# A change to a kernel

A Trainium2 kernel in raw Bass. Each change is traced through the code before it is run; then its result is given, and at the end why.

## The inputs

From the reference program:

~~~python
D_MODEL = 1024
BATCH = 1
SEQ = 1024
DEPTH = 2
N_MIXERS = 3
EPS = 1e-6
D_FF = 4 * D_MODEL
MLSTM_HEADS = 4
MLSTM_DV = D_MODEL // MLSTM_HEADS
MLSTM_DQK = MLSTM_DV // 2
MLSTM_CHUNK = 128
GATE_SOFTCAP = 15.0
MLSTM_QK = MLSTM_HEADS * MLSTM_DQK
MLSTM_IN = 2 * MLSTM_QK + 2 * D_MODEL + 2 * MLSTM_HEADS
DIFF_HEADS = 8
DIFF_DH = D_MODEL // (2 * DIFF_HEADS)
DIFF_DV = 2 * DIFF_DH
Q_BLOCK = 128
ROPE_THETA = 10000.0
SSD_INNER = 2 * D_MODEL
SSD_HEADDIM = 64
SSD_HEADS = SSD_INNER // SSD_HEADDIM
SSD_GROUPS = 8
SSD_STATE = 128
SSD_CONV = 4
SSD_CHUNK = 128
SSD_BC = SSD_GROUPS * SSD_STATE
SSD_CONV_DIM = SSD_INNER + 2 * SSD_BC
SSD_IN = SSD_INNER + SSD_CONV_DIM + SSD_HEADS
kernel_name = 'hybrid_mlstm_diffattn_ssd_trunk'
~~~

The reference program's inputs, by name, type and shape:

~~~text
x: float32 [1, 1024, 1024]
ln_mix: float32 [2, 1024]
ln_mlp: float32 [2, 1024]
w_up: float32 [2, 1024, 4096]
w_down: float32 [2, 4096, 1024]
ln_f: float32 [1024]
mlstm_w_in: float32 [1, 1024, 3080]
mlstm_b_gate: float32 [1, 8]
mlstm_norm: float32 [1, 1024]
mlstm_w_out: float32 [1, 1024, 1024]
diff_w_in: float32 [1, 1024, 3072]
diff_lam: float32 [1, 4, 64]
diff_norm: float32 [1, 128]
diff_w_out: float32 [1, 1024, 1024]
ssd_w_in: float32 [0, 1024, 6176]
ssd_conv_w: float32 [0, 4, 4096]
ssd_conv_b: float32 [0, 4096]
ssd_dt_bias: float32 [0, 32]
ssd_A_log: float32 [0, 32]
ssd_D: float32 [0, 32]
ssd_norm: float32 [0, 2048]
ssd_w_out: float32 [0, 2048, 1024]
~~~

## The kernel

This version passes the check below. Parts that the changes do not touch are left out, as marked.

~~~python
import math
import concourse.bass as bass
from concourse import mybir
from contextlib import ExitStack
import numpy as np
D = 1024
S = 1024
P = 128
NT = D // P
HALF = S // 2
NB = S // P
DFF = 4 * D
MH = 4
MV = D // MH
# ... lines 15 to 43 left out
        self.engine, self.sem, self.base, self.n = engine, sem, 0, 0
# ... lines 45 to 52 left out
class Feed:
    def __init__(self, do, total):
        self.do, self.total, self.at = do, total, 0
    def __call__(self, n):
        end = min(self.at + n, self.total)
        self.do(self.at, end)
        self.at = end
def trunk(nc, x, ln_mix, ln_mlp, w_up, w_down, ln_f, m_w_in, m_b, m_norm, m_w_out,
# ... lines 61 to 79 left out
    UNITS = 8
    STAGES = 7
# ... lines 82 to 86 left out
    def half_stage(layer, unit, s, q):
        return 2 * STAGES * UNITS * layer + 2 * stage_of(unit, s) + q + 1
    def read_at(layer, unit, q):
        return 2 * (UNITS * layer + unit) + q + 1
# ... lines 91 to 118 left out
    def norm_at(e, half=1):
        return e + 1 + sum(e > by_halves or (e == by_halves and half == 1) for by_halves in (2, 4))
# ... lines 121 to 131 left out
    with ExitStack() as ctx:
        def sem(name):
            return ctx.enter_context(nc.semaphore(name))
        def sb(name, shape, dt=f32, stack=ctx):
            return stack.enter_context(nc.sbuf_tensor(name, shape, dt))
# ... lines 137 to 141 left out
        acc = sb("acc", [P, 2, HALF])
# ... lines 143 to 146 left out
        ident = sb("ident", [P, P])
# ... lines 148 to 154 left out
        rstd = sb("rstd", [P, NB])
# ... lines 156 to 164 left out
        with ExitStack() as s:
            fout = sb("fout", [P, NT, D], stack=s)
# ... lines 167 to 210 left out
        a11 = sb("a11", [P, 4, HALF])
# ... lines 212 to 215 left out
        RAW = {"a11": a11, "a12u": a12u, "a12d": a12d, "a21": a21, "a22u": a22u, "a22d": a22d, "s": s_blk}
# ... lines 217 to 229 left out
        sc, gate_in, rows = sq, relu, flat(acc[:, :, :])
# ... lines 231 to 236 left out
        g_li, g_nb = hnf[0:MH, 0:S], hnf[0:MH, S:2 * S]
        g_m = m_cur[0:MH, 0]
        g_out = m_cur[:, 1]
        gain = gains[:, 0:5 * NT].rearrange("p (e t) -> p e t", t=NT)
        ROW = [0, 2, 1, 3, 4]
# ... lines 242 to 245 left out
        dps = ctx.enter_context(nc.psum_tensor("dps", [P, 2, HALF], f32))
        aps = ctx.enter_context(nc.psum_tensor("aps", [P, 4, HALF], f32))
        mps = ctx.enter_context(nc.psum_tensor("mps", [P, 2, HALF], f32))
        def x_bank(q):
            return aps[:, 2 * q:2 * q + 2]
# ... lines 251 to 257 stand in the diff
        gate_ld = sem("gate_ld")
        x_ld = [sem(f"x_ld{d}") for d in range(NT)]
        w_ld = [sem("w_ld0"), sem("w_ld1")]
        w_split = sem("w_split")
        first_hi = sem("first_hi")
# ... lines 263 to 265 left out
        act_ready = sem("act_ready")
        emit_hi = sem("emit_hi")
        hid_ready = sem("hid_ready")
        raw_ld = {n: sem(f"{n}_ld") for n in ("a11", "a12u", "a12d", "a21", "a22u", "a22d")}
# ... lines 270 to 274 left out
        hs_done = sem("hs_done")
        p1_read, p2_read, p5_read, u2_read = sem("p1_read"), sem("p2_read"), sem("p5_read"), sem("u2_read")
# ... lines 277 to 283 left out
        rstd_ready, bc_done = sem("rstd_ready"), sem("bc_done")
# ... lines 285 to 300 left out
        first_swapped, first_rot = [sem("first_q_swapped"), sem("first_k_swapped")], sem("first_rot")
        vt_done, vt_ready = sem("vt_done"), sem("vt_ready")
        s_done, max_ready, exp_done = sem("s_done"), sem("max_ready"), sem("exp_done")
        comb_ready, t_done, t_out = sem("comb_ready"), sem("t_done"), sem("t_out")
        pv_done, o_out = sem("pv_done"), sem("o_out")
# ... lines 306 to 312 stand in the diff
        def _(sp):
            def load_panel(g, slot, src):
                if g is not None:
                    sp.wait_ge(w_split, g - 2)
                sp.dma_start(w_raw[:, slot], src).then_inc(w_ld[slot], 16)
# ... lines 318 to 320 left out
            def load_x(start, end):
                for d in range(start, end):
# ... lines 323 to 329 left out
            gcol0 = 2 * MH * MQ + 2 * D
# ... lines 331 to 341 left out
            def swap_first(j, half):
                cut = slice(half * HALF, (half + 1) * HALF)
# ... lines 344 to 347 left out
            def load_tables():
                sp.wait_ge(hs_done, half_stage(0, UNITS - 1, 4, 1))
# ... lines 350 to 367 left out
            def mixer_loads(layer):
                def six(i, first=False):
                    g = G_MIX[layer] + 6 * i
                    for p in range(6):
# ... lines 372 to 400 left out
                        if first and p == (1 if layer == 0 else 5):
                            sp.wait_ge(act_ready, 32 * layer + 16)
# ... lines 403 to 448 left out
            def load_b(layer, c, s):
                g = stage_of(2 * c, s)
                sp.wait_ge(hs_done, half_stage(layer, 0, g - 3, 1))
# ... lines 452 to 454 left out
            def a11_free(layer, unit):
                sp.wait_ge(a_added, added_at(layer, unit, "s2", 1))
                sp.wait_ge(a_ready, half_stage(layer, unit, 0, 1))
            def mlp_loads(layer):
# ... lines 459 to 471 left out
                sp.wait_ge(act_ready, 16 * (2 * layer + 2))
# ... lines 473 to 478 left out
                sp.wait_ge(a_ready, half_stage(layer, 0, 4, 1))
# ... lines 480 to 482 left out
                for c in range(4):
                    up, down = 2 * c, 2 * c + 1
                    if c > 0:
                        sp.wait_ge(a_ready, half_stage(layer, up - 1, 5, 1))
                        load_a("a22d", down_block(layer, c, 2, 2))
                        sp.wait_ge(a_ready, half_stage(layer, up - 1, 6, 1))
# ... lines 489 to 495 left out
                        sp.wait_ge(a_ready, half_stage(layer, up, 4, 1))
                        load_a("a21", down_block(layer, c, 2, 1))
                        load_b(layer, c, 6)
                    if c < 3:
                        sp.wait_ge(a_ready, half_stage(layer, up, 6, 1))
                        load_a("a22u", up_block(layer, c + 1, 2, 2))
                        sp.wait_ge(a_added, added_at(layer, up, "s4", 1))
                        sp.wait_ge(a_ready, half_stage(layer, up, 1, 1))
# ... lines 504 to 506 left out
                        sp.wait_ge(a_ready, half_stage(layer, down, 3, 1))
# ... lines 508 to 511 left out
                sp.wait_ge(a_ready, half_stage(layer, 6, 1, 1))
# ... lines 513 to 517 left out
            for n in range(NB):
                for j in range(2):
                    sp.wait_ge(f_out[j], n + 1)
                sp.dma_start(out_v[:, n], fout[:, n]).then_inc(out_st, 16)
            sp.wait_ge(out_st, 16 * NB)
        @block.gpsimd
        def _(pool):
            nc.gpsimd.memset(w_raw[:, 0], 0.0).then_inc(const_ok, 1)
            nc.gpsimd.memset(ident[:, :], 0.0).then_inc(pool_chain, 1)
# ... lines 527 to 540 left out
            def split(g, slot, use, first=False, piece=NT, free=None, to=None):
                hi, lo = (w_hi[:, slot], w_lo[:, slot]) if to is None else to
                pool.wait_ge(w_ld[slot], 16 * use)
                if not first:
                    pool.wait_ge(half_done, 2 * (g - 1) if free is None else free)
# ... lines 546 to 556 left out
            for n in range(2, 2 * NT):
# ... lines 558 to 560 left out
                nc.gpsimd.tensor_tensor(acc[:, n % 2], acc[:, n % 2], sq[:, n % 2], ALU.add).then_inc(x_added, 1)
# ... lines 562 to 633 left out
            def a_sums(layer, unit):
# ... lines 635 to 639 left out
                for q in range(2):
                    pool.wait_ge(a_ready, half_stage(layer, unit - 1, 4 if up else 5, q))
                    nc.gpsimd.tensor_tensor(half_of(s_blk, q), half_of(a21, q), half_of(RAW[a22], q),
                                            ALU.add).then_inc(a_added, 1)
                pool.wait_ge(raw_ld["a11"], loaded_at(layer, unit))
# ... lines 645 to 647 left out
                for q in range(2):
                    pool.wait_ge(a_ready, half_stage(layer, unit, s1_at, q))
# ... lines 650 to 652 left out
                for q in range(2):
                    pool.wait_ge(a_ready, half_stage(layer, unit, s2_at, q))
# ... lines 655 to 688 left out
        def _(pe):
            def half_panel(g, slot, half, hi, lo, ready=None, base=0, hooks={}, order=range(NT), taken=None, weights=None):
# ... lines 691 to 693 left out
                pe.wait_ge(evac, 2 * g + half - 1 if taken is None else taken)
# ... lines 695 to 724 left out
            def sum_squares(e, to=mps):
                pe.wait_ge(act_ready, 16 * (e + 1))
# ... lines 727 to 730 left out
            def broadcast_rstd(e, to=aps):
                pe.wait_ge(rstd_ready, norm_at(e))
# ... lines 733 to 737 left out
            def broadcast_half(e, half):
                pe.wait_ge(rstd_ready, norm_at(e, half))
# ... lines 740 to 744 left out
            def first_half_sums(e):
                pe.wait_ge(act_ready, 16 * e + 8)
                pe.wait_ge(p4_read, read_at(e // 2 - 1, UNITS - 1, 1))
                sum_half(0, aps[:, 3:4]).then_inc(ss_done, 1)
            def second_half_sums(e):
                pe.wait_ge(act_ready, 16 * (e + 1))
                sum_half(1).then_inc(ss_done, 1)
            def first_panels(g, e):
                half_panel(g, g % 2, 0, *one, act_ready, 16 * e, order=HIGH_FIRST)
                half_panel(g, g % 2, 1, *one, act_ready, 16 * e, order=HIGH_FIRST,
                           hooks={1: lambda: broadcast_half(e, 0), 5: lambda: second_half_sums(e)})
                half_panel(g + 1, (g + 1) % 2, 0, *one, hooks={2: lambda: broadcast_half(e, 1)})
# ... lines 757 to 766 left out
            def bank_free(layer, unit, s, q):
                n = UNITS * layer + unit
                if unit % 2 == 0:
                    if s == 0 and unit > 0:
                        pe.wait_ge(p4_read, read_at(layer, unit - 1, q))
                    elif s == 1 and unit > 0:
                        pe.wait_ge(p2_read, read_at(layer, unit - 1, q))
                    elif s == 1 and q == 1:
                        pe.wait_ge(bc_read, layer + 1)
                    elif s == 2:
                        pe.wait_ge(p2_read, read_at(layer, unit, q))
                    elif s == 3:
                        pe.wait_ge(p1_read, read_at(layer, unit, q))
                    elif s == 4:
                        pe.wait_ge(u2_read, read_at(layer, unit, q))
                    elif s == 5:
                        pe.wait_ge(p5_read, read_at(layer, unit, q))
                    elif s == 6:
                        pe.wait_ge(u3_read, read_at(layer, unit, q))
                else:
                    if s == 0:
                        pe.wait_ge(p4_read, read_at(layer, unit - 1, q))
                    elif s == 1:
                        pe.wait_ge(p3_read, read_at(layer, unit - 1, q))
                    elif s == 2:
                        pe.wait_ge(p1_read, read_at(layer, unit, q))
                    elif s == 3:
                        pe.wait_ge(u2_read, read_at(layer, unit, q))
                    elif s == 4:
                        pe.wait_ge(p5_read, read_at(layer, unit, q))
                    elif s == 5:
# ... lines 798 to 804 stand in the diff
                to = (x_bank if (UP_OUT if up else DOWN_OUT)[s] == "x" else z_bank)(q)
                new = (UP_NEW if up else DOWN_NEW)[s]
                pe.wait_ge(a_ready, half_stage(layer, unit, s, q))
                bank_free(layer, unit, s, q)
                for n in range(2):
                    for k in range(4):
                        if q == n == 0 and k % 2 == 0:
                            if up and unit > 0:
                                if k == 0:
                                    pe.wait_ge(b_ld[g % 3], B_LOADS[layer, unit // 2, s])
                            else:
                                pe.wait_ge(b_ready, b_at(layer, unit, s, k // 2))
                        wh, wl = A_HI[slot][:, 2 * k + n], A_LO[slot][:, 2 * k + n]
                        nc.tensor.matmul(to[:, n], wh, ring[:, 0, k], start=new and k == 0, stop=False,
                                         skip_group_check=not new)
                        nc.tensor.matmul(to[:, n], wl, ring[:, 0, k], start=False, stop=False,
# ... lines 821 to 829 stand in the diff
                    if n == 1:
                        sum_squares(e, dps)
# ... lines 832 to 842 stand in the diff
                g, slot, (hi, lo) = G_OUT[layer], G_OUT[layer] % 2, y_parts(layer)
                rh, rl = piece(hi, k, half), piece(lo, k, half)
                nc.tensor.matmul(dps[:, half], w_hi[:, slot, k], rh, start=(k == 0), stop=False)
                nc.tensor.matmul(dps[:, half], w_lo[:, slot, k], rh, start=False, stop=False)
                return nc.tensor.matmul(dps[:, half], w_hi[:, slot, k], rl, start=False, stop=(k == NT - 1))
# ... lines 848 to 857 left out
            def second_tiles(layer, half, start, end):
# ... lines 859 to 862 left out
                for k in range(start, end):
# ... lines 864 to 867 left out
                if end == NT:
# ... lines 869 to 883 left out
            for s in range(NT + 2):
# ... lines 885 to 893 left out
                if s == 0:
                    pe.wait_ge(gain_ld, 16 * 5)
                    n_rows = 6 * NT + 1
                    nc.tensor.transpose(mps[:, 1, 0:n_rows], gain_rows,
                                        ident[0:n_rows, 0:n_rows]).then_inc(gain_done, 1)
                if s >= 2:
# ... lines 900 to 902 left out
                    for half in range(2):
                        pe.wait_ge(act_ready, 2 * d + half + 1)
# ... lines 905 to 1082 left out
            pe.wait_ge(p2_read, read_at(0, UNITS - 1, 0))
# ... lines 1084 to 1102 left out
            attention_start(0, first=True)
            attention_first(0, head_feed(0, 0), first=True)
# ... lines 1105 to 1108 left out
            def last_rows(half):
                pe.wait_ge(on_ready, AH + half)
                for n in range(4):
                    last = nc.tensor.transpose(aps[:, 1 + 2 * half, n * P:(n + 1) * P], o8[:, 4 * half + n], ident[:, :])
# ... lines 1113 to 1129 left out
            second_tiles(1, 0, 7, NT)
            second_tiles(1, 1, 1, 2)
            last_rows(1)
            second_tiles(1, 1, 2, 7)
            late_tiles(1, 1)
# ... lines 1135 to 1167 stand in the diff
        @block.scalar
        def _(act):
            for j in range(2):
                act.dma_start(gbias[32 * j:32 * j + MH, 0:1],
                              m_b[0, MH * j:MH * (j + 1)].rearrange("(p t) -> p t", t=1)).then_inc(const_ld, 16)
            act.dma_start(lam[:, :, :], a_lam[0].partition_broadcast(P)).then_inc(const_ld, 16)
            act.wait_ge(gain_ready, 1)
            def emit(e, d, half, n, ready, value):
                cut = slice(half * HALF, (half + 1) * HALF)
# ... lines 1177 to 1179 left out
                elif e > 0:
                    act.wait_ge(act_ready, n - 1)
                src = h[:, d, cut]
                last = nc.scalar.activation((acc if e == 0 and d == 0 else sq)[:, half], src, ACT.Square)
                if e == 0:
                    last = nc.scalar.activation(piece(one[0], d, half), src, ACT.Copy,
                                                scale=gain[:, ROW[e], d:d + 1])
                elif half == tokens(1):
                    last = nc.scalar.activation(b_ring[d // 4][:, 0, d % 4], src, ACT.Copy,
                                                scale=gain[:, ROW[e], d:d + 1])
                last.then_inc(emit_hi, 1)
            ch = Chain(act, act_chain)
            def split_y(layer, between=None):
                for half in range(2):
                    if half == 1 and between is not None:
# ... lines 1195 to 1199 left out
                    for t in range(EARLY[layer], NT):
                        cut = slice(half * HALF, (half + 1) * HALF)
                        nc.scalar.activation(piece(one[0], t, half), h[:, t, cut], ACT.Copy).then_inc(ysplit, 1)
# ... lines 1203 to 1211 left out
            def a_split(layer, unit, j):
# ... lines 1213 to 1224 left out
                elif name == "a11":
                    act.wait_ge(raw_ld["a11"], loaded_at(layer, unit))
                else:
                    act.wait_ge(raw_ld[name], loaded_at_own(layer, c))
                if a >= 3:
                    act.wait_ge(hs_done, half_stage(layer, 0, 0, 0) + a - 3)
                elif a >= 1:
                    act.wait_ge(half_done, 2 * (G_OUT[layer] + 6 + a))
                nc.scalar.activation(kt_view(A_HI[a % 3]), half_of(RAW[name], q), ACT.Copy).then_inc(a_hi, 1)
            def b_split(layer, unit, s, q):
                g = stage_of(unit, s)
                if g >= 3:
                    act.wait_ge(hs_done, half_stage(layer, 0, g - 3, 1))
# ... lines 1238 to 1240 left out
                if unit == 0:
# ... lines 1242 to 1246 left out
                    if s == 5:
                        for n in range(2):
                            d = 4 + 2 * q + n
                            last = nc.scalar.activation(to[:, n], h_block(2, 2, q)[:, n], ACT.Copy,
                                                        scale=gain[:, ROW[2 * layer + 1], d:d + 1])
# ... lines 1252 to 1268 left out
            def minuend(layer, q):
                for n in range(2):
                    d = 2 * q + n
                    last = nc.scalar.activation(a22d[:, d], h_block(1, 2, q)[:, n], ACT.Copy,
                                                scale=gain[:, ROW[2 * layer + 1], d:d + 1])
                last.then_inc(x12_ready, 1)
            def copy_out(layer, unit, s, q):
                act.wait_ge(hs_done, half_stage(layer, unit, s, q))
                if s == 0:
                    nc.scalar.activation(tiles_of(h11, q), x_bank(q), ACT.Copy).then_inc(p1_read, 1)
                elif s == 2:
                    nc.scalar.activation(tiles_of(h22, q), z_bank(q), ACT.Copy).then_inc(p5_read, 1)
                elif s == 3:
                    nc.scalar.activation(tiles_of(h12, q), x_bank(q), ACT.Copy).then_inc(u2_read, 1)
            def square(layer, c, block, q):
                if block < 3:
                    act.wait_ge(relu_ready, relu_at(layer, c, block, q))
                else:
                    act.wait_ge(p4_read, read_at(layer, 2 * c, q))
                t = tiles_of([h11, h22, h12, h21][block], q)
                nc.scalar.activation(t, t, ACT.Square).then_inc(h_ready, 1)
            def last_emit(layer, n):
# ... lines 1291 to 1295 left out
                act.wait_ge(read, read_at(layer, UNITS - 1, q))
                if n < 2:
                    act.wait_ge(a_added, added_at(layer, UNITS - 1, "s2", 1))
                else:
                    act.wait_ge(act_ready, 16 * e + n - 1)
# ... lines 1301 to 1303 left out
                else:
                    to = piece(one[0], d, half)
                    if n == 0:
                        act.wait_ge(a_ready, half_stage(layer, UNITS - 2, 6, 1))
                    elif n == 4:
                        act.wait_ge(b_ready, b_at(layer, UNITS - 1, 3, 1))
                    elif n == 8:
                        act.wait_ge(a_ready, half_stage(layer, UNITS - 1, 4, 1))
                    elif n == 12:
                        act.wait_ge(b_ready, b_at(layer, UNITS - 1, 6, 1))
                nc.scalar.activation(to, h[:, d, cut], ACT.Copy,
                                     scale=gain[:, ROW[e], d:d + 1]).then_inc(emit_hi, 1)
# ... lines 1316 to 1349 left out
            def down(layer, c):
                unit = 2 * c + 1
                for s in range(STAGES):
# ... lines 1353 to 1380 left out
            def first_high_part(n):
                g = G_MIX[1] + n
                act.wait_ge(w_ld[g % 2], 16 * ((g + 1) // 2))
                if n < 2:
                    act.wait_ge(hs_done, half_stage(0, UNITS - 1, 5, 1) + n)
                else:
                    act.wait_ge(half_done, 2 * (g - 1))
                nc.scalar.activation(w_hi[:, g % 2], w_raw[:, g % 2], ACT.Copy).then_inc(first_hi, 1)
            def last_emits(layer, s, q):
                at = {(4, 0): (0, 2), (4, 1): (2, 4), (5, 0): (4, 6), (5, 1): (6, 8), (6, 0): (8, 10),
                      (6, 1): (10, 16 if layer == 0 else 14)}.get((s, q), (0, 0))
# ... lines 1392 to 1407 stand in the diff
                    down(layer, c)
            for d in range(NT):
                for half in range(2):
                    emit(0, d, half, 2 * d + half, xt_copied, 2 * d + half + 1)
            act.wait_ge(z_ready, 3)
            ch.link(nc.scalar.activation(g_ti, g_z[0:MH], ACT.Tanh, scale=1.0 / CAP, bias=gbias[0:MH, 1:2]))
            ch.link(nc.scalar.activation(g_tf, g_z[32:32 + MH], ACT.Tanh, scale=1.0 / CAP,
                                         bias=gbias[32:32 + MH, 1:2]))
            ch.link(nc.scalar.activation(g_ex, g_tf, ACT.Exp, scale=-CAP))
            nc.scalar.activation(g_nlf, g_ex, ACT.Ln, bias=1.0)
            nc.scalar.activation(g_li, g_ti, ACT.Copy, scale=CAP).then_inc(gate_act, 1)
# ... lines 1419 to 1421 left out
            nc.scalar.activation(g_out[32:32 + MH], g_afloor, ACT.Exp, scale=2.0)
            nc.scalar.activation(g_out[64:64 + MH], g_akey, ACT.Exp)
            ch.link(nc.scalar.activation(rows[32:32 + MH], g_astate, ACT.Exp, scale=-1.0))
            nc.scalar.activation(rows_hl[32:32 + MH], rows[32:32 + MH], ACT.Copy)
            nc.scalar.activation(rows_hl[0:MH], g_m, ACT.Copy, scale=-1.0).then_inc(gate_act, 1)
            act.wait_ge(gates_ready, 1)
            def mlstm_core(hd):
# ... lines 1429 to 1432 left out
                for s in range(NB + 1):
                    if s < NB:
# ... lines 1435 to 1438 left out
                        if c < NB - 1:
                            nc.scalar.activation(kw[:, b], aps[:, b, 0:P], ACT.Copy, scale=cols[:, 2, c, ds(hd, 1)])
                        nc.scalar.activation(vt[:, b, 0:MV], aps[:, b, P:3 * P], ACT.Copy).then_inc(v_ready, 1)
# ... lines 1442 to 1445 left out
                    if s >= 1:
                        c, n, b = s - 1, 8 * hd + s - 1, (s - 1) % 2
                        act.wait_ge(n_done, n + 1)
                        nc.scalar.activation(hn[:, c], aps[:, 2 + b, 0:MV + 1], ACT.Copy)
                        nc.scalar.activation(flat(relu[:, :, :])[:, b * MV:(b + 1) * MV], aps[:, 2 + b, 0:MV], ACT.Square,
                                             scale=(0.5 / MV) ** 0.5, accum_out=small[:, 3, c:c + 1]).then_inc(num_out, 1)
            def mlstm_last():
# ... lines 1453 to 1462 left out
                for s in range(NB + 1):
                    if s < NB:
# ... lines 1465 to 1470 left out
                        nc.scalar.activation(vt[:, b, 0:MV], aps[:, b, P:3 * P], ACT.Copy).then_inc(v_ready, 1)
# ... lines 1472 to 1475 left out
                    if s >= 1:
# ... lines 1477 to 1479 left out
                        nc.scalar.activation(flat(relu[:, :, :])[:, b * MV:(b + 1) * MV], aps[:, 2 + b, 0:MV], ACT.Square,
                                             scale=(0.5 / MV) ** 0.5, accum_out=small[:, 3, c:c + 1]).then_inc(num_out, 1)
            def last_sigmoid():
                act.wait_ge(evac, 2 * G_OUT[0])
                nc.scalar.activation(mo[:, 1, HALF:S], mo[:, 1, HALF:S], ACT.Sigmoid).then_inc(sig_ready, 1)
# ... lines 1485 to 1490 left out
            act.wait_ge(hs_done, half_stage(0, UNITS - 1, 6, 1))
            act.wait_ge(act_ready, 16 * 3)
            first_high_part(2)
            first_high_part(3)
            def split_q(hd, c):
                if c == 0:
                    act.wait_ge(rot_ready, 2 * hd + 1)
                nc.scalar.activation(q_hi[MAP[c], c], a_next[MAP[c], 0], ACT.Copy).then_inc(qk_hi, 1)
            def split_k(hd):
                act.wait_ge(rot_ready, 2 * hd + 2)
                for c in range(2):
                    nc.scalar.activation(k_st[MAP[c], c], a_next[MAP[c], 1], ACT.Copy).then_inc(qk_hi, 1)
# ... lines 1503 to 1518 left out
            def step(hd, s, more=False, follows=True):
                m, n = s - 1, 8 * hd + s - 1
                for t in range(BATCHES[m]):
# ... lines 1522 to 1526 left out
                    nc.scalar.activation(at[:, 3 * t:3 * t + k],
                                         mps[:, u % 2, 0:k * P].rearrange("p (n d) -> p n d", d=P),
                                         ACT.Copy).then_inc(t_out, 1)
# ... lines 1530 to 1538 left out
                nc.scalar.activation(o8[:, m], mps[:, 0, 3 * P:4 * P], ACT.Copy,
                                     scale=small[:, 11, m:m + 1])
                nc.scalar.activation(acc[:, m % 2, 0:P], mps[:, 0, 3 * P:4 * P], ACT.Square,
                                     scale=small[:, 11, m:m + 1],
# ... lines 1543 to 1553 left out
            split_k(0)
            attention_start(0)
            step(0, 1, follows=False)
            with act.Fori(0, AH - 1) as hd:
                attention_core(hd, True)
            attention_core(AH - 1, False)
# ... lines 1560 to 1571 stand in the diff
            def emit(e, d, half, n):
                cut = slice(half * HALF, (half + 1) * HALF)
                dve.wait_ge(emit_hi, n + 1)
                if e == 0:
                    nc.vector.scalar_tensor_tensor(piece(one[1], d, half), h[:, d, cut], gain[:, ROW[e], d:d + 1],
                                                   piece(one[0], d, half).bitcast(f32), ALU.mult,
                                                   ALU.subtract).then_inc(act_ready, 1)
                    return
                nc.vector.tensor_tensor(acc[:, half], acc[:, half], sq[:, half], ALU.add).then_inc(act_ready, 1)
                if half == tokens(1):
                    ring = b_ring[d // 4]
                    nc.vector.scalar_tensor_tensor(ring[:, 1, d % 4], h[:, d, cut], gain[:, ROW[e], d:d + 1],
                                                   ring[:, 0, d % 4].bitcast(f32), ALU.mult,
                                                   ALU.subtract).then_inc(b_ready, 1)
            def rsqrt_seed(v, y):
                ch.link(nc.vector.tensor_scalar(y.bitcast(i32), v.bitcast(i32), -0.5,
                                                float(0x5F3759DF - 0x400000 - 0x80000000), ALU.mult, ALU.add))
            def rsqrt_step(v, y, t):
                ch.link(nc.vector.tensor_tensor(t, v, y, ALU.mult))
                ch.link(nc.vector.tensor_tensor(t, t, y, ALU.mult))
                return nc.vector.scalar_tensor_tensor(y, t, -1.5, y, ALU.add, ALU.mult)
# ... lines 1593 to 1599 left out
            def norm(e, sums=mps):
                dve.wait_ge(ss_done, norm_at(e))
                v, t = scratch(sums[:, 0], 2 * NB)
                ch.link(nc.vector.tensor_scalar(v, sums[:, 0, 0:NB], 0.5 / D, 0.5 * EPS, ALU.mult, ALU.add))
                rsqrt_of_twice(v, rstd[:, :], t).then_inc(rstd_ready, 1)
# ... lines 1605 to 1608 left out
            def norm_half(e, half, sums):
                cut = slice(4 * half, 4 * half + 4)
                dve.wait_ge(ss_done, norm_at(e, half))
                v, t = scratch(sums[:, 0], 2 * NB, 4)
                ch.link(nc.vector.tensor_scalar(v, sums[:, 0, cut], 0.5 / D, 0.5 * EPS, ALU.mult, ALU.add))
                rsqrt_of_twice(v, rstd[:, cut], t).then_inc(rstd_ready, 1)
            def copy_rstd(e, half):
                dve.wait_ge(bc_done, norm_at(e, half))
# ... lines 1617 to 1621 left out
            def add_h(g, d, half, done=None, bank=None):
                cut = slice(half * HALF, (half + 1) * HALF)
                dve.wait_ge(half_done, 2 * g + half + 1 if done is None else done)
                nc.vector.tensor_tensor(h[:, d, cut], h[:, d, cut], dps[:, half] if bank is None else bank,
                                        ALU.add).then_inc(evac, 1)
# ... lines 1627 to 1659 left out
            def a_rest(layer, unit, j):
# ... lines 1661 to 1666 left out
                dve.wait_ge(a_hi, half_stage(layer, unit, s, q))
# ... lines 1668 to 1719 left out
            def early_sum(layer, unit, which, q):
# ... lines 1721 to 1723 left out
                if which == "s1":
                    dve.wait_ge(raw_ld["a21"], loaded_at(layer, unit))
                    dve.wait_ge(raw_ld[a22], loaded_at_own(layer, unit // 2))
                    if unit == 1:
                        dve.wait_ge(a_ready, half_stage(layer, 0, 5, q))
                    last = nc.vector.tensor_tensor(half_of(s_blk, q), half_of(a21, q), half_of(RAW[a22], q), ALU.add)
                elif which == "s3":
                    dve.wait_ge(raw_ld["a11"], loaded_at(layer, unit))
                    dve.wait_ge(a_added, added_at(layer, unit, "s1", q))
                    last = nc.vector.tensor_tensor(half_of(a21, q), half_of(a11, q), half_of(a21, q), ALU.subtract)
                elif which == "s2":
                    dve.wait_ge(a_ready, half_stage(layer, unit, s1_at, q))
                    last = nc.vector.tensor_tensor(half_of(s_blk, q), half_of(s_blk, q), half_of(a11, q), ALU.subtract)
                else:
                    dve.wait_ge(raw_ld[a12], loaded_at_own(layer, unit // 2))
                    dve.wait_ge(a_ready, half_stage(layer, unit, s2_at, q))
# ... lines 1740 to 1745 left out
            def up_add(layer, unit, s, q):
                dve.wait_ge(hs_done, half_stage(layer, unit, s, q))
                n = read_at(layer, unit, q)
                if s == 1:
                    dve.wait_ge(p1_read, n)
                    t = tiles_of(h11, q)
                    nc.vector.tensor_tensor(t, t, z_bank(q), ALU.add).then_inc(p2_read, 1)
                elif s == 4:
                    dve.wait_ge(p5_read, n)
                    t = tiles_of(h22, q)
                    nc.vector.tensor_tensor(t, t, x_bank(q), ALU.add).then_inc(u3_read, 1)
                elif s == 5:
                    dve.wait_ge(u2_read, n)
                    t = tiles_of(h12, q)
                    nc.vector.tensor_tensor(t, t, z_bank(q), ALU.add).then_inc(p3_read, 1)
# ... lines 1761 to 1765 left out
            def up_relu(layer, unit, s, q):
                n = read_at(layer, unit, q)
                if s == 1:
                    dve.wait_ge(p2_read, n)
# ... lines 1770 to 1778 left out
            def down_add(layer, unit, s, q):
                dve.wait_ge(hs_done, half_stage(layer, unit, s, q))
# ... lines 1781 to 1784 left out
                nc.vector.tensor_tensor(to, to, src, ALU.add).then_inc(read, 1)
# ... lines 1786 to 1788 left out
            def mlp_rstd(layer):
                dve.wait_ge(bc_done, norm_at(2 * layer + 1))
                ch.link(nc.vector.tensor_copy(rstd_bc[:, :, :], mps[:, 0:2]))
                nc.vector.memset(acc[:, :, :], 0.0).then_inc(bc_read, 1)
# ... lines 1793 to 1902 left out
            def last_emit(layer, n):
# ... lines 1904 to 1910 left out
                add = nc.vector.tensor_tensor(acc[:, half], acc[:, half], a11[:, n % 2], ALU.add)
# ... lines 1912 to 1986 left out
            for c in range(NB):
# ... lines 1988 to 1992 left out
                end = slice((c + 1) * P - 1, (c + 1) * P)
# ... lines 1994 to 2121 left out
            def mlstm_last():
# ... lines 2123 to 2127 left out
                for s in range(NB):
# ... lines 2129 to 2139 left out
                    if s >= 1:
                        c, n, b = s - 1, 8 * hd + s - 1, (s - 1) % 2
                        dve.wait_ge(n_done, n + 1)
                        if c == 0:
                            nc.vector.tensor_copy(st[:, 1], mps[:, 0, 0:MV + 1]).then_inc(st_ready, 1)
                        else:
                            dve.wait_ge(st_ready, (NB - 1) * hd + c)
                            nc.vector.scalar_tensor_tensor(st[:, 1 - b], st[:, b],
                                                           sc[:, c // 4, (c % 4 + 1) * P - 1:(c % 4 + 1) * P],
                                                           mps[:, 0, 0:MV + 1], ALU.mult,
                                                           ALU.add).then_inc(st_ready, 1)
# ... lines 2151 to 2207 left out
            def combine(hd, m):
# ... lines 2209 to 2214 left out
                nc.vector.scalar_tensor_tensor(ee[:, 0, 0:w], ee[:, 1, 0:w], small[:, 1, m:m + 1],
                                               ee[:, 0, 0:w], ALU.mult, ALU.add).then_inc(comb_ready, 1)
# ... lines 2217 to 2285 left out
            def last_root(half):
                cut = slice(4 * half, 4 * half + 4)
                v, t = scratch(aps[:, 1 + 2 * half], 0, 4)
                return v, small[:, 2, cut], t
            def last_root_start(half):
                v, y, t = last_root(half)
                dve.wait_ge(o_out, 8 * (AH - 1) + 4 * half + 4)
                ch.link(nc.vector.tensor_scalar(v, small[:, 3, 4 * half:4 * half + 4], 0.5 / (D // AH), 0.5 * EPS,
                                                ALU.mult, ALU.add))
# ... lines 2295 to 2317 left out
            dve.wait_ge(first_reloaded, 16 * sum(IN_RING))
            add_h(G_OUT[1], 0, 0)
            last_out(1)
            ch.link(nc.vector.memset(acc[:, :, :], 0.0))
            dve.wait_ge(oy_out, 2 * AH)
# ... lines 2323 to 2340 stand in the diff
def kernel(**inputs):
    import concourse.bacc as _bacc
    from concourse.bass_utils import run_bass_kernel_spmd as _run
    nc = _bacc.Bacc("TRN2", target_bir_lowering=False, num_devices=1)
    arrays, args = {}, []
# ... lines 2346 to 2350 left out
    args.append(nc.dram_tensor("out", (1, S, D), mybir.dt.float32, kind="ExternalOutput").ap())
    trunk(nc, *args)
    return _run(nc, [arrays], core_ids=[0]).results[0]["out"]
~~~

## The check

Each version is built for the chip and then run in the instruction-level simulator with its race detector on. The run must end, and the outputs must be finite and agree with the reference within bounds. A version can fail by a data race, a semaphore race, a deadlock, NaN or inf, wrong values, a read of memory that it has not written, or a refusal by the build. The simulator fills memory that was never written with NaN and refuses most reads of bytes that still belong to an earlier tile. The race detector takes semaphore waits and drains, with what follows from them, as order. Queue order serves between TensorE's matmuls and transposes, except in the row-tile case below; on another engine it does not order a compute instruction's write after an earlier compute instruction's read, whatever the distance. It also counts as data races, when nothing orders them, two engines on one PSUM bank and 32-partition quadrant, reads included; two matmuls from different row tiles of one tiling mode into one bank and quadrant; and two Pool instructions in which different Q7 cores both read or both write the same 16 partitions, the cores being counted from each operand's start partition. A wait on an engine's compute instruction covers its earlier compute instructions. Most reads of SBUF or PSUM bytes last written under another tensor's name are refused, padding included.

## Change 1, to the kernel above

~~~diff
--- before.py
+++ after.py
@@ -251,7 +251,7 @@
         def z_bank(q):
             return (dps if q == 0 else mps)[:, 0:2]
         def out_bank(n, j):
-            return [aps[:, 2 * j], dps[:, j], mps[:, j]][n % 3]
+            return [aps[:, 2 * j], dps[:, j], mps[:, j]][n % 2 if n < 4 else (n - 2) % 3]
         gain_ld, const_ld, cs_ld = sem("gain_ld"), sem("const_ld"), sem("cs_ld")
         gain_done, gain_ready = sem("gain_done"), sem("gain_ready")
         gate_split, z_ready = sem("gate_split"), sem("z_ready")
@@ -306,7 +306,8 @@
         on_ready = sem("on_ready")
         oy_done, oy_out = sem("oy_done"), sem("oy_out")
         ft_done, out_st = sem("ft_done"), sem("out_st")
-        f_out = [sem("f_out_dve"), sem("f_out_act")]
+        f_out = [sem("f_out_first"), sem("f_out_second")]
+        last_piece = sem("last_piece")
         last_add, last_square = sem("last_add"), sem("last_square")
         block = ctx.enter_context(nc.Block())
         @block.sync
@@ -798,7 +799,7 @@
                         pe.wait_ge(u3_read, read_at(layer, unit, q))
                     elif s == 6:
                         pe.wait_ge(p3_read, read_at(layer, unit, q))
-            def half_product(layer, unit, s, q, hook=None):
+            def half_product(layer, unit, s, q, hook=None, first=None):
                 up = unit % 2 == 0
                 g = stage_of(unit, s)
                 slot, ring = (2 * g + q) % 3, b_ring[g % 3]
@@ -821,9 +822,21 @@
                                          skip_group_check=not new)
                         last = nc.tensor.matmul(to[:, n], wh, ring[:, 1, k], start=False, stop=(k == 3),
                                                 skip_group_check=not new)
+                    if first is not None and n == 0:
+                        last.then_inc(first, 1)
                     if hook:
                         hook(n)
                 last.then_inc(hs_done, 1)
+            def out_block(n):
+                for j in range(2):
+                    if n in (2, 3):
+                        pe.wait_ge(f_out[j], n - 1)
+                    elif n > 4:
+                        pe.wait_ge(f_out[j], n - 2)
+                    for d in range(4):
+                        last = nc.tensor.transpose(out_bank(n, j)[:, d * P:(d + 1) * P],
+                                                   h[:, 4 * j + d, n * P:(n + 1) * P], ident[:, :])
+                    last.then_inc(ft_done, 1)
             def mlp(layer):
                 e = 2 * layer + 1
                 def norm_hook(n):
@@ -832,11 +845,21 @@
                 def next_hook(n):
                     if n == 1 - layer:
                         first_half_sums(2 * layer + 2)
-                hooks = {(0, 0, 0): norm_hook, (UNITS - 1, STAGES - 1, 0): next_hook}
+                    elif layer == 1:
+                        pe.wait_ge(rstd_ready, norm_at(4, 0))
+                        pe.wait_ge(emit_hi, 16 * 4 + 8)
+                        out_block(0)
+                def last_hook(n):
+                    if layer == 1 and n == 0:
+                        pe.wait_ge(p2_read, read_at(1, UNITS - 1, 0))
+                        out_block(1)
+                hooks = {(0, 0, 0): norm_hook, (UNITS - 1, STAGES - 1, 0): next_hook,
+                         (UNITS - 1, STAGES - 1, 1): last_hook}
                 for unit in range(UNITS):
                     for s in range(STAGES):
                         for q in range(2):
-                            half_product(layer, unit, s, q, hooks.get((unit, s, q)))
+                            end = (layer, unit, s, q) == (1, UNITS - 1, STAGES - 1, 1)
+                            half_product(layer, unit, s, q, hooks.get((unit, s, q)), last_piece if end else None)
                         if unit == s == 0:
                             broadcast_rstd(e, mps)
             def out_tile(layer, half, k):
@@ -1135,33 +1158,19 @@
             second_tiles(1, 1, 7, NT)
             other_panels(1)
             mlp(1)
-            def out_block(n):
-                for j in range(2):
-                    if n >= 3:
-                        pe.wait_ge(f_out[j], n - 2)
-                    for d in range(4):
-                        last = nc.tensor.transpose(out_bank(n, j)[:, d * P:(d + 1) * P],
-                                                   h[:, 4 * j + d, n * P:(n + 1) * P], ident[:, :])
-                    last.then_inc(ft_done, 1)
             def last_sums(squares, first=False):
                 for j in range(4):
                     last = nc.tensor.matmul(aps[:, 1, 4 + j:5 + j], squares[:, j * P:(j + 1) * P], ones[:, 0:1],
                                             start=(first and j == 0), stop=True,
                                             skip_group_check=not (first and j == 0))
                 return last
-            pe.wait_ge(act_ready, 16 * 4 + 14)
+            out_block(2)
+            pe.wait_ge(act_ready, 16 * 4 + 15)
             last_sums(acc[:, 1], first=True)
-            pe.wait_ge(rstd_ready, norm_at(4, 0))
-            out_block(0)
-            pe.wait_ge(last_square, 1)
-            last_sums(a11[:, 0])
             pe.wait_ge(last_square, 2)
             last_sums(a11[:, 1]).then_inc(ss_done, 1)
-            pe.wait_ge(p2_read, read_at(1, UNITS - 1, 0))
-            out_block(1)
+            out_block(3)
             pe.wait_ge(last_add, 2)
-            out_block(2)
-            out_block(3)
             pe.wait_ge(emit_hi, 16 * 5)
             for n in range(4, NB):
                 out_block(n)
@@ -1392,16 +1401,22 @@
                 for n in range(*at):
                     if layer == 0 and n == 14:
                         first_high_part(1)
+                    if layer == 1 and n == 12:
+                        out_half(0, 0)
+                        out_half(0, 1)
                     last_emit(layer, n)
-            def last_pair():
-                cut = slice(HALF, S)
-                for n in range(2):
-                    act.wait_ge(last_add, n + 1)
-                    act.wait_ge(act_ready, 16 * 4 + 13 + n)
-                    nc.scalar.activation(a11[:, n], h[:, 2 + n, cut], ACT.Square).then_inc(last_square, 1)
-                for n in range(2):
-                    nc.scalar.activation(h[:, 2 + n, cut], h[:, 2 + n, cut], ACT.Copy,
-                                         scale=gain[:, ROW[4], 2 + n:3 + n]).then_inc(emit_hi, 1)
+            def out_half(n, j):
+                act.wait_ge(rstd_ready, norm_at(4, n // 4))
+                act.wait_ge(ft_done, 2 * n + j + 1)
+                nc.scalar.activation(fout[:, n, j * HALF:(j + 1) * HALF], out_bank(n, j), ACT.Copy,
+                                     scale=rstd[:, n:n + 1]).then_inc(f_out[j], 1)
+            def last_square_of(n):
+                act.wait_ge(last_add, n + 1)
+                act.wait_ge(act_ready, 16 * 4 + 13 + n)
+                nc.scalar.activation(a11[:, n], h[:, 2 + n, HALF:S], ACT.Square).then_inc(last_square, 1)
+            def last_scale_of(n):
+                nc.scalar.activation(h[:, 2 + n, HALF:S], h[:, 2 + n, HALF:S], ACT.Copy,
+                                     scale=gain[:, ROW[4], 2 + n:3 + n]).then_inc(emit_hi, 1)
             def mlp(layer):
                 for c in range(4):
                     up(layer, c)
@@ -1560,12 +1575,16 @@
             split_y(1)
             emissions(3, G_OUT[1])
             mlp(1)
-            last_pair()
-            for n in range(NB):
-                act.wait_ge(rstd_ready, norm_at(4, n // 4))
-                act.wait_ge(ft_done, 2 * n + 2)
-                nc.scalar.activation(fout[:, n, HALF:D], out_bank(n, 1), ACT.Copy,
-                                     scale=rstd[:, n:n + 1]).then_inc(f_out[1], 1)
+            out_half(1, 1)
+            last_square_of(0)
+            last_scale_of(0)
+            last_square_of(1)
+            out_half(2, 1)
+            last_scale_of(1)
+            out_half(3, 0)
+            out_half(3, 1)
+            for n in range(4, NB):
+                out_half(n, 1)
         @block.vector
         def _(dve):
             ch = Chain(dve, dve_chain)
@@ -2323,18 +2342,28 @@
             split_y(1, (1,))
             out_product(1)
             mlp(1)
-            dve.wait_ge(hs_done, half_stage(1, UNITS - 1, 6, 1))
-            for n in range(2):
+            def last_piece_add(n):
+                if n == 0:
+                    dve.wait_ge(last_piece, 1)
+                else:
+                    dve.wait_ge(hs_done, half_stage(1, UNITS - 1, 6, 1))
                 nc.vector.tensor_tensor(h[:, 2 + n, HALF:S], h[:, 2 + n, HALF:S], z_bank(1)[:, n],
                                         ALU.add).then_inc(last_add, 1)
             def out_half(n):
                 dve.wait_ge(rstd_ready, norm_at(4, n // 4))
+                dve.wait_ge(f_out[0], n)
                 dve.wait_ge(ft_done, 2 * n + 1)
                 nc.vector.tensor_scalar(fout[:, n, 0:HALF], out_bank(n, 0), rstd[:, n:n + 1], None,
                                         ALU.mult).then_inc(f_out[0], 1)
-            out_half(0)
+            last_piece_add(0)
+            out_half(1)
+            dve.wait_ge(last_square, 1)
+            dve.wait_ge(act_ready, 16 * 4 + 14)
+            nc.vector.tensor_tensor(acc[:, 1], acc[:, 1], a11[:, 0], ALU.add).then_inc(act_ready, 1)
+            last_piece_add(1)
+            out_half(2)
             norm_half(4, 1, aps[:, 1:2])
-            for n in range(1, NB):
+            for n in range(4, NB):
                 out_half(n)
 _INS = ["x", "ln_mix", "ln_mlp", "w_up", "w_down", "ln_f", "mlstm_w_in", "mlstm_b_gate", "mlstm_norm",
         "mlstm_w_out", "diff_w_in", "diff_lam", "diff_norm", "diff_w_out"]
~~~

### Trace

1. The diff, in order.
- `out_bank`: the index becomes n%2 for n<4, else (n-2)%3. Banks touched: aps 0/2, dps, mps.
- Semaphores: `f_out` is renamed and `last_piece` is new.
- `half_product`: `first` puts an increment on the last n=0 matmul.
- `out_block` moves up and has new `f_out` waits.
- Hooks: blocks 0 and 1 now go inside the last two half products.
- PE tail: the sums of a11[:, 0] go, the act_ready wait becomes 79, and blocks 2 and 3 move.
- ACT: `out_half(n, j)` is new. Halves (0,0) and (0,1) run inside `last_emits`; the rest is interleaved with squares and scales.
- DVE: `last_piece_add`, an extra add into acc[:, 1], and `out_half` for n = 1, 2, 4..7 with a wait on `f_out[0]`.

2. Banks by block:
- 0 → aps[2j]
- 1 → dps[j]
- 2 → aps[2j]
- 3 → dps[j]
- 4 → mps[j]
- 5 → aps[2j]
- 6 → dps[j]
- 7 → mps[j]

PE waits on `f_out[j]`: block 2 needs 1, block 3 needs 2, block 5 needs 3, block 6 needs 4, block 7 needs 5. Each value is the count that includes the previous user of the bank, provided that increments arrive in block order. Block 4 has no `f_out` wait, but `pe.wait_ge(last_add, 2)` covers both reads of mps.

3. Does the early use of the banks collide with the running product? Block 0 is issued in `next_hook` at n=1 of (7, 6, q=0), whose output by `last_hook`'s p2_read wait is dps. Block 0 goes to aps banks 0 and 2. `first_half_sums` used aps bank 3, and waited p4_read of q=1. The readers of the aps x banks in the last stages stand in left-out lines. However, block 0 also waits rstd_ready 6, the last DVE instruction of `norm_half`, and emit_hi 72. No fault is visible here. Block 1 goes to dps after `pe.wait_ge(p2_read, read_at(1, UNITS - 1, 0))`, the wait that it had before.

4. Do the hooks misplace an increment? `last` in `half_product` is a local name, and `out_block` has its own. So `hs_done` stays on the product's last matmul, at n=1. `last_piece` goes on the n=0 matmul, q=1, while hs_done goes on the n=1 matmul: different instructions. `last_piece_add(0)` reads mps bank 0 while PE writes mps bank 1 for n=1; the banks differ. The PSUM rule concerns bank × quadrant, so this is allowed.

5. Can the early blocks hang? Block 0 needs emit_hi 72: `last_emits` runs n = 6, 7 at (5,1), giving 64+8, before anything of (6,0). rstd_ready 6 (norm_at(4,0) = 4+1+1) needs ss_done from `first_half_sums`, issued at n=0 of the same product. ACT at n=12 waits ft_done 1 and 2, both from block 0, and that PE work needs no later ACT step. Block 1 needs DVE's q=0 add, whose hs_done is already on a matmul. Block 2 needs `f_out` 1 from ACT (0,0) and (0,1). DVE's `out_half(1)` needs `f_out[0]` 1 and ft_done 3. No cycle appears.

6. The sums of the last pieces. act_ready after n=13 is 78. DVE waits last_square 1 and act_ready 78, adds a11[:, 0] into acc[:, 1], and gives 79. PE waits 79 and then sums acc[:, 1]; the removed matmul over a11[:, 0] is thereby replaced. `last_square_of(1)` waits last_add 2 and act_ready 78, so a11[:, 1] is free. The second group goes to aps[:, 1] columns 4..7 with no start, onto bits set by the first group: it accumulates. norm_half waits ss_done 7. Operands are SBUF fp32, legal on DVE. The count closes.

7. Scaled h for blocks 4 and later: emit_hi reaches 64+14+2 = 80 after `last_scale_of(1)`, and PE waits 80. `last_scale_of(0)` follows the square of the same piece on ACT and rewrites the bytes that square read, a write after an earlier read on the same engine. The old `last_pair` had square 0, square 1, scale 0 with no wait between square 0 and its scale. Here `last_scale_of(0)` comes right after `last_square_of(0)` with no wait at all. By the check's rule, queue order does not order this write after the read. The old code had act waits after square 0: last_add 2 and act_ready 78, neither covering square 0. And old scale 1 followed square 1 with only scale 0 between. Thus this alone does not distinguish the versions; the same-piece read and write run in the same element order, but the page offers no rule that closes it. It stays a small doubt.

8. Who increments `f_out[0]`? Block 0: ACT. Block 1: DVE. Block 2: DVE. Block 3: ACT, `out_half(3, 0)`. Blocks 4..7: DVE. The counting waits need block order. DVE's has `dve.wait_ge(f_out[0], n)`, so DVE 1 follows ACT 0, and DVE 4 waits for 4. Does ACT's block 3 follow DVE's block 2? ACT waits only `rstd_ready` 6 and `ft_done` 7.

9. What does ft_done 7 imply? PE's block 3, j=0, waited `f_out[0]` ≥ 2, that is ACT 0 and DVE 1. PE before it waited act_ready 79 (DVE's added add, before `last_piece_add(1)`) and last_square 2 (ACT, after last_add 2, DVE's `last_piece_add(1)`). DVE's `out_half(2)` is issued after that add. Nothing PE or ACT waits on comes from DVE's `out_half(2)` or later: norm_half's rstd_ready would be 7, while `norm_at(4, 3 // 4)` is norm_at(4, 0) = 6. ACT's own (2,1) waits ft_done 6 only. So the increments of DVE 2 and ACT 3 on `f_out[0]` are unordered.

10. Which waits can be met by either? SP's `sp.wait_ge(f_out[j], n + 1)` for n=2 is a wait for 3: the state 2 plus ACT 3 meets it while DVE is still writing fout[:, 2, 0:HALF]. PE's block 5 waits `f_out[0]` ≥ 3 before it overwrites aps bank 0, which DVE 2 reads; emit_hi 80 before it comes from ACT and adds no order to DVE 2. DVE itself waits 4, which needs both. Real timing would favour DVE 2, since ACT has more to do, so a plain value error is unlikely; a detector that goes by order sees the ambiguity. `f_out[1]` is incremented by ACT alone, in order 0..7.

11. Weighing. The certain defect on every schedule is the wait for 3 on `f_out[0]`, which can be met by ACT's block 3 or DVE's block 2. It would be reported as a semaphore race; the same gap could be named as a data race on fout or aps bank 0. Values and termination look right otherwise. The forecast is a semaphore race.

Verdict before the run: it fails with a semaphore race (chance of passing: 10 in 100).

### Result

The version failed with a semaphore race.

~~~text
SemaphoreRace: Activation (I-13660) increments semaphore 220:f_out_first from 3 to 4 and is not ordered after SP (I-667)'s wait for it >= 3, which can be met by DVE (I-16956) (incremented it to 3) and also by this update: on hardware the wait may pass after either.
~~~

## Trying a fix

Steps 8 to 10 found it: ACT's `out_half(3, 0)` takes `f_out_first` from 3 to 4, unordered after DVE's `out_half(2)`, which meets SP's wait for 3. ACT must wait for 3 first; that also orders it for PE's block 5. Other ACT increments of `f_out[0]` need nothing.

~~~diff
--- before.py
+++ after.py
@@ -1582,4 +1582,5 @@
             out_half(2, 1)
             last_scale_of(1)
+            act.wait_ge(f_out[0], 3)
             out_half(3, 0)
             out_half(3, 1)
~~~

Only ACT 0, DVE 1 and DVE 2 can make the count 3, since DVE 4 waits for 4. So ACT 3 comes after every increment that SP and PE count. DVE 2 needs `ft_done` 5 and no later ACT step, so no cycle arises. The remaining risks are the in-place scale right after its square, which resembles accepted old code, and the early write of `fout[:, 0]` over space whose other users are left out. Chance of passing: 80 in 100.

The patched version passed the check.

The pass confirms that the added wait closes the semaphore race, that no cycle forms and that no second fault shows in the simulator; the patched version was not run on a chip. The patch cures the fault. It gives up one overlap: ACT can no longer do block 3's first half, or what follows it, while DVE still has block 2's.

## Why change 1 failed

The deciding rule is the check's, and the message reports a breach of it. An increment that a wait did not count is safe when it is ordered after the wait, or after the increments that the wait counted; ACT's was ordered after neither. Before the change each semaphore had one supplier, DVE for `f_out[0]` and ACT for `f_out[1]`, so the order of that engine's own increments kept every count in block order.

On a chip, ACT overtaking DVE would let SP send `fout[:, 2]` with its first half unfinished, and let PE's block 5 overwrite aps bank 0 during DVE's read. The Trainium skill's overview says that engines run in parallel and synchronize only through semaphores. The fault is thus real there, though that timing looks rare and was not run.

The trace in hindsight. The forecast of the trace was right. Steps 8 and 9 decided it, and step 10 named SP's wait for 3.

Step 7 is false where it says that the old code had "no wait between square 0 and its scale". `last_add` 2 and `act_ready` 78 stood between them; the same step says so next, and rightly adds that neither covers square 0. Its doubt about `last_scale_of(0)` straight after `last_square_of(0)` is settled for the checker: the patched version keeps both calls.

Step 9 says that ACT's (2,1) "waits ft_done 6 only". It also waits for `rstd_ready` 6, which adds no order after DVE's block 2.

Step 10's second exposure, block 5 over aps bank 0, is closed by the same added wait. Step 3 rested on left-out lines for the readers of the aps banks. The pass settles that doubt and step 5's search for a cycle for the simulator only.

To carry over. When a change splits the increments of one counting semaphore between two engines, list who supplies each value. For each wait on an intermediate value, check that every increment it does not count is ordered after that wait or after the increments it counts, directly or through other waits, whichever engine hands over to the other. Here DVE waited for ACT, but ACT did not wait for DVE, and no other wait gave that order.
